# A change to a kernel

A Trainium2 kernel in raw Bass. Each change is traced through the code before it is run; then its result is given, and at the end why.

## The inputs

From the reference program:

~~~python
D_MODEL = 1024
BATCH = 1
SEQ = 256
DEPTH = 2
N_A_LAYERS = DEPTH // 2
N_B_LAYERS = DEPTH - N_A_LAYERS
N_DENSE = (DEPTH + 1) // 2
N_MOE = DEPTH // 2
CONV_K = 31
N_HEADS = 16
HEAD_DIM = D_MODEL // N_HEADS
MOBA_BLOCK = 256
MOBA_TOPK = 3
Q_CHUNK = 32
D_FF = ((8 * D_MODEL // 3 + 255) // 256) * 256
N_EXPERTS = 8
TOP_K_EXPERTS = 2
D_FF_EXPERT = 7 * D_MODEL // 2
ALPHA = (2.0 * DEPTH) ** 0.25
BETA = (8.0 * DEPTH) ** -0.25
LN_EPS = 1e-5
NEG_INF = -1e30
ADA_INIT = 0.5
DEPTH_2 = 1
CHUNK = 64
N_PREV_CHUNKS = 8
BAND = (N_PREV_CHUNKS + 1) * CHUNK
HEAD_DIM_2 = 64
N_HEADS_ATTN = 8
N_HEADS_RWKV = 8
D_ATTN = N_HEADS_ATTN * HEAD_DIM_2
D_RWKV = N_HEADS_RWKV * HEAD_DIM_2
REL_CLIP = 128
DECAY_LORA = 64
AAA_LORA = 64
MV_LORA = 32
GATE_LORA = 160
N_GROUPS = 4
EXPERTS_PER_GROUP = 8
N_EXPERTS_2 = N_GROUPS * EXPERTS_PER_GROUP
TOP_K_IN_GROUP = 2
D_EXPERT = 256
D_PLE = 256
DEEPNORM_ALPHA = (2 * DEPTH_2) ** 0.25
DEEPNORM_BETA = (8 * DEPTH_2) ** -0.25
Q0 = 0
def setup_inputs(seed=0):
    out = dict(first_inputs(seed))
    for name, value in second_inputs(seed + 1).items():
        if name != "x":
            out[name + "_2"] = value
    return out
def setup_inputs(seed=0):
    import zlib
    import numpy as np
    out = dict(_drawn_inputs(seed))
    spreads = {}
    factors = {'ada_b': 3.056,
     'conv_in_b': 4.486,
     'conv_dw_b': 4.397,
     'conv_norm_b': 5.362,
     'conv_out_b': 3.159,
     'kv_ada_b': 4.901,
     'router_b': 2.863,
     'rel_bias_2': 36.92,
     'decay_up_2': 7.658,
     'aaa_base_2': 6.919,
     'k_k_2': 54.183,
     'k_a_2': 8.0,
     'r_k_2': 3.43,
     'gn_g_2': 29.677,
     'gn_b_2': 38.956,
     'router_grp_bias_2': 8.0,
     'router_exp_bias_2': 21.713,
     'w_branch_attn_2': 2.682}
    for name, (base, spread) in spreads.items():
        noise = np.random.default_rng([zlib.crc32(name.encode()), seed]).standard_normal(out[name].shape)
        drawn = base * np.exp(spread * noise) if base else spread * noise
        out[name] = jnp.asarray(drawn.astype(out[name].dtype))
    for name, factor in factors.items():
        out[name] = (out[name] * factor).astype(out[name].dtype)
    return out
~~~

## The kernel

This version passes the check below. Parts that the changes do not touch are left out, as marked.

~~~python
import math
from contextlib import ExitStack
import concourse.bass as bass
from concourse import mybir
F32 = mybir.dt.float32
F32R = mybir.dt.float32r
I32 = mybir.dt.int32
ALU = mybir.AluOpType
ACT = mybir.ActivationFunctionType
AX = mybir.AxisListType.X
P = 128
UNIT = 2048
# ... lines 13 to 27 left out
    def mark(self, label, sem, value):
        self.marks[label] = (sem, value)
    def at(self, label):
        if label not in self.marks and not self.known:
            return self.sem("stored"), 1
        sem, value = self.marks.get(label) or self.known[label]
        return self.sem(sem), value
class Engine:
    def __init__(self, tally, eng, name):
        self.t, self.eng, self.name = tally, eng, name
        self.stage = "start"
        self.last = None
    def tick(self, label=None):
        name = f"{self.name} {self.stage}"
        self.t.count[name] = self.t.count.get(name, 0) + 1
        self.last = (name, self.t.count[name])
        if label:
            self.t.mark(label, *self.last)
        return self.t.sem(name)
    def own(self):
        return self.t.sem(self.last[0]), self.last[1]
# ... lines 49 to 61 left out
    at, n = {}, 0
# ... lines 63 to 68 left out
        at[name] = n
        n += rows
    return at, n
def block_pair(nc, A, out, known):
    D, S = 1024, A["x"].shape[1]
    KT, TT = D // P, S // P
# ... lines 75 to 87 left out
    def add(key, w, c0, cols=256, kt=KT, split=True, r0=0):
# ... lines 89 to 107 left out
    def down(j):
        add(("ffn2", j), w2, 0, D, 2, r0=256 * j)
        for _ in range(3):
            if late:
                key = late.pop(0)
# ... lines 113 to 177 left out
    at_unit = {u[0]: n for n, u in enumerate(units)}
# ... lines 179 to 181 left out
    with ExitStack() as ctx:
        T = Tally(nc, ctx, known)
# ... lines 184 to 192 left out
        Hh, Hl = sb("Hh", [P, KT, S], F32R), sb("Hl", [P, KT, S], F32R)
        g_at = nc.sbuf_base
        Gh, Gl = sb("Gh", [P, KT, S], F32R), sb("Gl", [P, KT, S], F32R)
        GhF = nc.alloc_sbuf_tensor_at("GhF", [P, KT, S], F32, offset=g_at)
        GlF = nc.alloc_sbuf_tensor_at("GlF", [P, KT, S], F32, offset=g_at + 4 * KT * S)
        tA, tB, tD, scr, tC = (sb(n, [P, KT, S]) for n in ("tA", "tB", "tD", "scr", "tC"))
        xg_hi = nc.alloc_sbuf_tensor_at("xg_hi", [P, 8, KT, P], F32R, offset=arena)
        xg_lo = nc.alloc_sbuf_tensor_at("xg_lo", [P, 8, KT, P], F32R, offset=arena + 4 * 8 * KT * P)
# ... lines 201 to 204 left out
        psel = nc.alloc_sbuf_tensor_at("psel", [P, TT, 8 * P], F32R, offset=uT_at)
        gb = sb("gb", [P, KT])
        ident = sb("ident", [P, P])
        means = sb("means", [P, P])
# ... lines 209 to 215 stand in the diff
        fold = sb("fold", [P, len(FOLDS), 2, KT])
        alibi = sb("alibi", [P, 3 * P])
        pr = sb("pr", [P, 4, 3 * P])
        prT = sb("prT", [P, 3, 3 * P])
        small = sb("small", [P, 4, 6])
        ones = sb("ones", [P, P])
        before = sb("before", [P, P])
# ... lines 223 to 225 left out
        EM, GM = 32, 4
# ... lines 227 to 231 left out
        XA2 = nc.alloc_sbuf_tensor_at("XA2", [P, HEADS2, 64], F32, offset=held[0])
# ... lines 233 to 238 left out
        RT = pr[:, :, :].rearrange("p a b -> p (a b)")[:, 0:12 * TT * EM].rearrange("p (r a e) -> p r a e", r=12, a=TT)
# ... lines 240 to 245 left out
        mask = sb("mask", [P, 9, GM])
# ... lines 247 to 254 left out
        def weights(n):
            key, split, kt, c, _ = units[n]
# ... lines 257 to 260 left out
        def landed(e, n):
# ... lines 262 to 264 left out
        def take(pe, job, group="A"):
            i = T.rot.get(group, 0)
            T.rot[group] = i + 1
            b = GROUPS[group][i % len(GROUPS[group])]
            if T.occupant.get(b):
                pe.eng.wait_ge(*T.at("ev " + T.occupant[b]))
            T.occupant[b] = job
            T.banks[job] = b
            return bank[b]
        def ps(job):
            return bank[T.known.get("bank", {}).get(job, 0)]
# ... lines 276 to 286 left out
        def col(name, kt, i=0):
            r = ROW[name] + i
            return cols[:, kt, r:r + 1]
        flat = lambda t: t[:, :, :].rearrange("p a b -> p (a b)")
        uF = flat(uT)
        rel = prT[0:HEADS2, 0, :]
        du, gu1, gu2 = (flat(scr)[:, 512 * i:512 * i + 512] for i in range(3))
        Q2, K2 = tD[:, 0:4, :], tD[:, 4:8, :]
        V2 = tC[:, 0:4, :].rearrange("p (a k) t -> p a (k t)", a=TT)
        MA = GlF[:, :, :]
        prF, prTF, sF, gF = flat(pr), flat(prT), flat(scr), flat(GhF)
        m_su, m_sl16, m_d16 = (alibi[:, P * i:P * i + P] for i in range(3))
# ... lines 299 to 310 stand in the diff
        rF = flat(relb)
# ... lines 312 to 320 stand in the diff
        hid = [flat(tC)[:, 1024 + 512 * i:1536 + 512 * i] for i in range(2)]
        p_in = uF[:, 0:512].rearrange("p (a d) -> p a d", a=TT)
        cpad = scr[:, 0, :].rearrange("p (k m) -> p k m", k=KT)
        pairs = [(0, p) for p in range(12)] + [(2, p) for p in range(4)] + [(1, p) for p in range(12)]
        at_pair = {p: n for n, p in enumerate(pairs)}
        def ada_row(pair):
            r = 2 + 2 * (at_pair[pair] % 3)
            return scr[:, r:r + 2, :].rearrange("p k t -> p (k t)")
        nxt = {"act": 0, "dve": 0}
        def split_hi(act, upto):
            while nxt["act"] <= min(upto, len(units) - 1):
# ... lines 332 to 335 left out
                key, split, kt, c, _ = units[n]
# ... lines 337 to 344 left out
        def split_lo(dve, upto):
            while nxt["dve"] <= min(upto, len(units) - 1):
                n = nxt["dve"]
                if units[n][4] is None:
                    break
                nxt["dve"] += 1
                key, split, kt, c, _ = units[n]
                if not split:
                    continue
                i = split_before[n]
                landed(dve, n)
                dve.eng.wait_ge(T.sem("hi_done"), i + 1)
                if i >= SPLIT:
                    dve.eng.wait_ge(T.sem("unit_done"), after_split(i - SPLIT) + 1)
                nc.vector.tensor_tensor(ring_lo[:, i % SPLIT, 0:kt * c], ring_raw[:, n % RAW, 0:kt * c],
                                        ring_hi[:, i % SPLIT, 0:kt * c].bitcast(F32),
                                        ALU.subtract).then_inc(T.sem("lo_done"), 1)
        split_units = [n for n, u in enumerate(units) if u[1]]
        after_split = lambda i: split_units[i]
        def attention(pe, name, heads, Q, K, V, between=None):
# ... lines 365 to 399 left out
            for j in range(pairs + 2):
# ... lines 401 to 403 left out
                    between(2 * j)
                    between(2 * j + 1)
                if 1 <= j <= pairs:
# ... lines 407 to 412 stand in the diff
            def job(name, body, waits=(), group="A"):
                b = take(pe, name, group)
                for label in waits:
                    pe.eng.wait_ge(*T.at(label))
                body(b).then_inc(pe.tick("mm " + name), 1)
            def each(n, one):
                def body(b):
                    for i in range(n):
# ... lines 421 to 445 stand in the diff
            def prod(l, rr):
                return each(8, lambda b, n: mm(b[chunk(n % 2), chunk(n // 2)], l(n // 2)[chunk(n % 2), :],
                                               rr(n // 2)[chunk(n % 2), :], start=True, stop=True))
            def tok(a):
                cs = slice(a * P, (a + 1) * P)
                for q, (name, src) in enumerate((("ktok", kt_), ("btok", bt_))):
                    job(f"{name} {a}", each(4, lambda b, i: nc.tensor.transpose(
                        b[:, i * P:(i + 1) * P], src[:, i, cs], ident[:, :])), group=f"q{q}")
            def outer(a, name, l, rr):
                cs = slice(a * P, (a + 1) * P)
# ... lines 456 to 481 left out
            def zv(a, q):
                n = f"{a} {q}"
                pe.eng.wait_ge(*T.at(f"Mak {n}"))
                pe.eng.wait_ge(*T.at("Vtok"))
# ... lines 486 to 627 left out
            y_s(3)
            state_u(3)
            y_u(1)
            for name, tile, w in (("gm", lambda k: yT[:, k, :], "y 1"), ("gv", lambda k: GhF[:, k, :], "y squared")):
# ... lines 632 to 673 stand in the diff
                    act.eng.wait_ge(*T.at(f"mm {name} {a}"))
                    if a:
                        act.eng.wait_ge(*T.at("mm S 1"))
                    run(dst, ps(f"{name} {a}")[:, :], ACT.Copy).then_inc(act.tick(f"ev {name} {a}"), 1)
# ... lines 678 to 695 left out
            def turn_x(a, q, o):
                n = f"{a} {q}"
                act.eng.wait_ge(*T.at(f"mm TR {n} {o}"))
                run(mT[q], ps(f"TR {n} {o}")[:, 0:256], ACT.Copy).then_inc(act.tick(f"ev TR {n} {o}"), 1)
# ... lines 700 to 703 left out
            def state_u(c):
                b0 = slice(64 * (c % 2), 64 * (c % 2) + 64)
                act.eng.wait_ge(*T.at(f"mm U {c}"))
                if c == 2:
                    act.eng.wait_ge(*T.at("mm yu 0"))
                run(U[b0, :], ps(f"U {c}")[b0, :], ACT.Copy).then_inc(act.tick(f"ev U {c}"), 1)
                T.mark(f"U {c}", *act.last)
            def y_out(a):
                act.eng.wait_ge(*T.at(f"mm yu {a}"))
                run(yT[:, :, a * P:(a + 1) * P], four(ps(f"ys {a}")[:, :]), ACT.Copy).then_inc(act.tick(f"ev ys {a}"), 1)
# ... lines 714 to 739 left out
            run(GhF[:, 0:4, :], yT, ACT.Square).then_inc(act.tick("y squared"), 1)
            for j in range(2):
                act.eng.wait_ge(*T.at(f"mm gv {j}"))
                run(GhF[:, 4 + 2 * j:6 + 2 * j, :], ps(f"gv {j}")[:, :].rearrange("p (k t) -> p k t", k=2),
                             ACT.Sqrt, scale=1.0 / 64, bias=eps[:, 1:2]).then_inc(act.tick(f"ev gv {j}"), 1)
# ... lines 745 to 806 stand in the diff
            by_head = lambda t, q: t.rearrange("p (i q) t -> p i q t", q=2)[:, :, q, :]
            def masked(a, q, job, dst, mask, n):
                label = f"{job} {a} {q}"
                dve.eng.wait_ge(*T.at("mm " + label))
                tt(dst, four(ps(label)[:, 0:4 * n]), mask, ALU.mult).then_inc(dve.tick("ev " + label), 1)
                T.mark(label, *dve.last)
            def strict(a):
                for q in range(2):
                    masked(a, q, "At", four(mAt[q]), half(m_su), 64)
                    dve.eng.wait_ge(*dve.own())
                    tt(four(mSt[q]), four(mAt[q]), half(m_d16), ALU.mult).then_inc(dve.tick(), 1)
# ... lines 818 to 821 left out
                for q in range(2):
                    tt(by_head(XA[a], q), four(mSt[q]), half(m_one), ALU.add).then_inc(dve.tick(f"TX {a} {q} 0"), 1)
# ... lines 824 to 827 left out
            def add(a, q, job, mark):
                x = by_head(XA[a], q)
                dve.eng.wait_ge(*T.at("mm " + job))
                tt(x, x, four(ps(job)[:, 0:256]), ALU.add).then_inc(dve.tick("ev " + job), 1)
                T.mark(f"TX {a} {q} {mark}", *dve.last)
            def off(a, q, o):
                tt(four(mSt[q]), four(mAt[q]), half((m_o32, m_o64)[o]), ALU.mult).then_inc(dve.tick(f"off {a} {q} {o}"), 1)
            def state_p(c):
                b0 = slice(64 * (c % 2), 64 * (c % 2) + 64)
                for q in range(2):
# ... lines 838 to 840 left out
                    tt(part(Pm), four(ps(f"P {c} {q}")[b0, 0:256]), part(ZV[c // 2]), ALU.add)                        .then_inc(dve.tick(f"ev P {c} {q}"), 1)
                T.mark(f"P {c}", *dve.last)
            def state_s(c):
# ... lines 844 to 846 left out
                tt(Sc, Sc, four(ps(f"S {c}")[:, 0:256]), ALU.add).then_inc(dve.tick(f"ev S {c}"), 1)
# ... lines 848 to 919 left out
        def moe_pe(pe, m, H):
            mm, eng, nm = nc.tensor.matmul, pe.eng, m.name
            U, SB = m.first, split_before[m.first]
# ... lines 923 to 1083 left out
        def moe_act(act, m):
            run, eng, nm = nc.scalar.activation, act.eng, m.name
            U, SB = m.first, split_before[m.first]
# ... lines 1087 to 1165 left out
        def moe_dve(dve, m):
            tt, ts, stt = nc.vector.tensor_tensor, nc.vector.tensor_scalar, nc.vector.scalar_tensor_tensor
            eng, nm, E = dve.eng, m.name, m.E
            U, SB = m.first, split_before[m.first]
            R = m.groups
            n_log = E + (R if R > 1 else 0)
            L, sel, sh = RT[:, 5, :, :], RT[:, 0, :, :], RT[:, 2, :, :]
# ... lines 1173 to 1251 left out
            for hf in range(2):
                cs = slice(512 * hf, 512 * hf + 512)
# ... lines 1254 to 1309 left out
            def hidden(n):
# ... lines 1311 to 1316 left out
                for e in range(512 // w):
                    cs = slice(e * w, (e + 1) * w)
# ... lines 1319 to 1467 left out
        def conv_dve(dve, blocks, done, count=None):
# ... lines 1469 to 1524 left out
        def softmax_rest(dve, name, heads, bias, lo, hi, between=None):
            tt, ts, stt = nc.vector.tensor_tensor, nc.vector.tensor_scalar, nc.vector.scalar_tensor_tensor
# ... lines 1527 to 1563 left out
        def _(eng):
# ... lines 1565 to 1571 left out
            flat = lambda ap: ap
# ... lines 1573 to 1628 left out
            def lora():
# ... lines 1630 to 1683 left out
        def _(eng):
# ... lines 1685 to 1721 left out
            pool.eng.wait_ge(*T.at("a1 done"))
            def keep_blocks(m, n):
                v = m.rearrange("p (b j) -> p b j", j=n)
                pool.eng.wait_ge(*pool.own())
                eng.affine_select(out=v, in_=v, compare_op=ALU.is_ge, fill=0.0, base=0,
                                            pattern=[[-n, P // n], [0, n]], channel_multiplier=1).then_inc(pool.tick(), 1)
                pool.eng.wait_ge(*pool.own())
                eng.affine_select(out=v, in_=v, compare_op=ALU.is_ge, fill=0.0, base=n - 1,
                                            pattern=[[n, P // n], [0, n]], channel_multiplier=-1).then_inc(pool.tick(), 1)
# ... lines 1731 to 1734 left out
            for k in range(2):
                b0 = slice(64 * k, 64 * k + 64)
                pool.eng.wait_ge(*pool.own())
                eng.tensor_copy(m_one[b0, :], ident[b0, b0]).then_inc(pool.tick(), 1)
            pool.eng.wait_ge(*pool.own())
            for m, sign, op, n in ((m_su, 1, ALU.is_gt, 64), (m_sl16, -1, ALU.is_gt, 16), (m_iu, 1, ALU.is_ge, 64)):
# ... lines 1741 to 1744 left out
                keep_blocks(m, n)
# ... lines 1746 to 1748 left out
            keep_blocks(m_d16, 16)
            pool.eng.wait_ge(*T.at("m1 psel read"))
            eng.memset(uT[:, :, PAD - 1:PAD], 0.0).then_inc(pool.tick("u padded again"), 1)
            pool.eng.wait_ge(*T.at("rel landed"))
# ... lines 1753 to 1761 stand in the diff
            eng.tensor_tensor(m_o64, m_o64, m_o32, ALU.subtract).then_inc(pool.tick(), 1)
            pool.eng.wait_ge(*pool.own())
            eng.tensor_tensor(m_o32, m_o32, m_d16, ALU.subtract).then_inc(pool.tick(), 1)
            for m in (m_o64, m_o32, m_d16):
                stack(m)
            T.mark("chunk masks", *pool.last)
        @block.tensor
        def _(eng):
            pe = Engine(T, eng, "pe")
            mm = nc.tensor.matmul
            def ready(n):
# ... lines 1773 to 1781 left out
            def columns(key, job, Xh, Xl, fresh=None):
                n = at_unit[key]
                kt, c = units[n][2], units[n][3]
                jobs = [job] if c <= 2 * P else [f"{job}.{i}" for i in range(c // (2 * P))]
                banks = [take(pe, i) for i in jobs]
                ready(n)
                wh, wl = weights(n)
                for blk in range(c // P):
                    o = banks[blk // 2][:, (blk % 2) * S:(blk % 2 + 1) * S]
                    for k in range(kt):
                        if fresh and blk == 0:
                            pe.eng.wait_ge(*T.at(f"hi {fresh} {k}"))
                            pe.eng.wait_ge(*T.at(f"lo {fresh} {k // 2}"))
                        cs = slice(blk * P, (blk + 1) * P)
                        mm(o, wh[:, k, cs], Xh[:, k, :], start=(k == 0), stop=False)
                        mm(o, wh[:, k, cs], Xl[:, k, :], start=False, stop=False)
                        last = mm(o, wl[:, k, cs], Xh[:, k, :], start=False, stop=(k == kt - 1))
                unit_end(last, n)
                for i in jobs:
                    T.mark("mm " + i, "unit_done", n + 1)
            def rows_of(key, job, Xh, Xl):
# ... lines 1803 to 1807 left out
                for t in range(TT):
                    o = b[:, t * c:(t + 1) * c]
                    ts = slice(t * P, (t + 1) * P)
# ... lines 1811 to 1932 left out
            def ffn_down(j):
# ... lines 1934 to 1938 left out
                for cb in range(KT):
                    cs = slice(cb * P, (cb + 1) * P)
# ... lines 1941 to 1977 left out
            pe.eng.wait_ge(*T.at("Hh wo"))
            pe.eng.wait_ge(*T.at("Hl wo"))
            for j in range(4):
                columns(("wo", j), f"wo {j}", Hh, Hl)
            ln_stats("ln2", tA, 0, 16)
            pe.stage = "m1"
            moe_pe(pe, m1, tD)
            rest_pe(pe, m1, tD)
            ln_stats("ln3", tA, 26, 16)
            pe.stage = "b2"
            ln_stats("ln4", tA, 0, 20)
            for j in range(8):
# ... lines 1990 to 1999 stand in the diff
            pe.eng.wait_ge(*T.at("Gl b2"))
            for j in range(2):
                columns(("wa", j), f"wa {j}", Gh[:, 0:4, :], Gh[:, 4:8, :])
            rwkv_pe(pe)
            for j in range(4):
                columns(("gb", j), f"gb {j}", Hh, Hl)
            pe.eng.wait_ge(*T.at("Gh wb"))
            pe.eng.wait_ge(*T.at("Gl wb"))
            for j in range(2):
                columns(("wb", j), f"wb {j}", Gh[:, 0:4, :], Gh[:, 4:8, :])
            keep_busy(18)
            pe.eng.wait_ge(*T.at("Hh mix"))
            pe.eng.wait_ge(*T.at("Hl mix"))
# ... lines 2013 to 2020 left out
            pe.eng.wait_ge(*T.at("p landed"))
# ... lines 2022 to 2035 left out
        def _(eng):
# ... lines 2037 to 2099 left out
            for j in range(4):
                act.eng.wait_ge(*T.at(f"normed conv {j}"))
                for k in (2 * j, 2 * j + 1):
                    run(tD[:, k, :], tA[:, k, :], ACT.Silu, bias=col("conv_norm_b", k),
                                 scale=col("conv_norm_g", k)).then_inc(act.tick(), 1)
# ... lines 2105 to 2110 left out
            def gated(l, v, key, job, bias=None):
                for j in range(4):
# ... lines 2113 to 2115 left out
                    for b in range(2):
                        k = 2 * j + b
                        run(tB[:, k, :], ps(f"{job} {j}")[:, b * S:(b + 1) * S], ACT.Identity,
                                     scale=mod(l, v, k), bias=gb[:, k:k + 1] if bias else 0.0).then_inc(act.tick(f"ev {job} {j}"), 1)
# ... lines 2120 to 2150 left out
            for i in range(4):
                act.eng.wait_ge(*T.at(f"ffn down {NP - 1}"))
                act.eng.wait_ge(*T.at("mods 0 5"))
                for b in range(2):
                    k = 2 * i + b
                    run(tB[:, k, :], ps(f"ffn acc {i}")[:, b * S:(b + 1) * S], ACT.Identity,
                                 scale=mod(0, 5, k)).then_inc(act.tick(f"ev ffn acc {i}"), 1)
# ... lines 2158 to 2178 left out
            for j in range(4):
                split_hi(act, at_unit[("q", j)] + 2)
                act.eng.wait_ge(*T.at(f"mm q {j}"))
                run(tD[:, 2 * j:2 * j + 2, :], ps(f"q {j}")[:, :].rearrange("p (k t) -> p k t", k=2),
                             ACT.Copy, scale=0.125).then_inc(act.tick(f"ev q {j}"), 1)
# ... lines 2184 to 2195 left out
            act.eng.wait_ge(*T.at("m1 done"))
            for k in range(KT):
                run(tD[:, k, :], tC[:, k, :], ACT.Identity, scale=mod(1, 5, k)).then_inc(act.tick(f"gated m1 {k}"), 1)
# ... lines 2199 to 2203 left out
            for j in range(8):
                split_hi(act, at_unit[("rw", j)] + 2)
# ... lines 2206 to 2208 left out
                if j >= 4:
                    act.eng.wait_ge(*T.at(f"mix {j - 4}"))
                run(uT[:, k:k + w, PAD:PAD + S],
                             ps(f"rw {j}")[:, 0:w * S].rearrange("p (k t) -> p k t", k=w), ACT.Copy).then_inc(act.tick(f"ev rw {j}"), 1)
            for j in range(2):
# ... lines 2214 to 2220 stand in the diff
                    act.eng.wait_ge(*T.at(f"mm {key} {j}"))
# ... lines 2222 to 2233 stand in the diff
            rwkv_act(act)
            act.stage = "b2 end"
            for j in range(4):
                split_hi(act, at_unit[("gb", j)] + 2)
                act.eng.wait_ge(*T.at(f"mm gb {j}"))
                act.eng.wait_ge(*T.at("y out"))
                run(tA[:, 2 * j:2 * j + 2, :], ps(f"gb {j}")[:, :].rearrange("p (k t) -> p k t", k=2),
                             ACT.Sigmoid).then_inc(act.tick(f"ev gb {j}"), 1)
            T.mark("gate b", *act.last)
            split_hi(act, at_unit[("wb", 1)] + 2)
# ... lines 2244 to 2257 left out
            for j in range(4):
                split_hi(act, at_unit[("pg", j)] + 2)
                act.eng.wait_ge(*T.at(f"mm pg {j}"))
                run(tB[:, 2 * j:2 * j + 2, :], ps(f"pg {j}")[:, :].rearrange("p (k t) -> p k t", k=2),
                             ACT.Sigmoid).then_inc(act.tick(f"ev pg {j}"), 1)
# ... lines 2263 to 2272 left out
        def _(eng):
            dve = Engine(T, eng, "dve")
            tt, ts, stt = nc.vector.tensor_tensor, nc.vector.tensor_scalar, nc.vector.scalar_tensor_tensor
            def halves_lo(name, dst, src, hi):
                for j in range(4):
                    s = slice(2 * j, 2 * j + 2)
                    dve.eng.wait_ge(*T.at(f"hi {name} {j}"))
                    tt(dst[:, s, :], src[:, s, :], hi[:, s, :].bitcast(F32), ALU.subtract).then_inc(dve.tick(), 1)
# ... lines 2281 to 2364 left out
            done = {}
# ... lines 2366 to 2455 left out
            for k in range(KT):
                dve.eng.wait_ge(*T.at(f"gated m1 {k}"))
                stt(tA[:, k, :], xT[:, k, :], ALPHA, tD[:, k, :], ALU.mult, ALU.add).then_inc(dve.tick(f"z ln3 {k}"), 1)
# ... lines 2459 to 2467 left out
            for j in range(8):
# ... lines 2469 to 2473 left out
                d = (tA if j < 4 else tB)[:, k:k + w, :]
                tt(d, u[:, :, PAD - 1:PAD - 1 + S], u[:, :, PAD:PAD + S], ALU.subtract).then_inc(dve.tick(), 1)
                dve.eng.wait_ge(*dve.own())
                for i in range(w):
                    blk = 2 * j + i
                    mu = (col("tok_mix_2", blk) if blk < 8 else col("tok_mix_2", blk - 8, 1) if blk < 14
# ... lines 2480 to 2488 stand in the diff
            softmax_rest(dve, "a2", HEADS2, lambda h, c0, w: (relb[:, h, P:S] if c0 == 0 else relb[:, h, :], None),
                         Gh[:, 4:8, :], Gh)
            T.mark("Gl b2", *dve.last)
            T.mark("a2 done", *dve.last)
            split_lo(dve, at_unit[("wa", 1)] + 2)
            dve.eng.wait_ge(*T.at("gate a"))
            for j in range(2):
                for i in range(2):
                    dve.eng.wait_ge(*T.at(f"mm wa {j}.{i}"))
                    k = 4 * j + 2 * i
                    tt(MA[:, k:k + 2, :], MA[:, k:k + 2, :],
                                ps(f"wa {j}.{i}")[:, :].rearrange("p (k t) -> p k t", k=2), ALU.mult).then_inc(dve.tick(f"ev wa {j}.{i}"), 1)
# ... lines 2501 to 2504 left out
            dve.eng.wait_ge(*T.at("gate b"))
            for j in range(2):
                split_lo(dve, at_unit[("wb", j)] + 2)
                for i in range(2):
# ... lines 2509 to 2513 left out
                    tt(tC[:, k:k + 2, :], tC[:, k:k + 2, :], MA[:, k:k + 2, :], ALU.add).then_inc(dve.tick(f"f mix {2 * j + i}"), 1)
# ... lines 2515 to 2529 left out
            for k in range(KT):
                stt(tA[:, k, :], xT[:, k, :], ALPHA2, tC[:, k, :], ALU.mult, ALU.add).then_inc(dve.tick(f"z ln6 {k}"), 1)
# ... lines 2532 to 2577 left out
~~~

## The check

Each version is built for the chip and then run in the instruction-level simulator with its race detector on. The run must end, and the outputs must be finite and agree with the reference within bounds. A version can fail by a data race, a semaphore race, a deadlock, NaN or inf, wrong values, a read of memory that it has not written, or a refusal by the build. The simulator fills memory that was never written with NaN and refuses most reads of bytes that still belong to an earlier tile.

## Change 1, to the kernel above

~~~diff
--- before.py
+++ after.py
@@ -209,7 +209,7 @@
         mh_at = nc.sbuf_base
         mh = sb("mh", [P, 8, P], F32R)
         stat = nc.alloc_sbuf_tensor_at("stat", [P, 2, S], F32, offset=mh_at)
-        turn2 = nc.alloc_sbuf_tensor_at("turn2", [P, 512], F32, offset=mh_at + 2048)
+        gg = nc.alloc_sbuf_tensor_at("gg", [P, 4, S], F32, offset=mh_at)[:, :, :]
         eps = sb("eps", [P, 2])
         warm = sb("warm", [P, 1])
         FOLDS = {"ffnin": (0, 0, 4, 3), "kv": (1, 2, 1, 0), "q": (1, 1, 1, 0), "m1": (2, 1, 4, 3)}
@@ -299,12 +299,13 @@
         m_o32, m_o64, m_d64 = prF[:, 1024:1152], prTF[:, 1024:1152], uF[:, 2048:2176]
         four = lambda t: t.rearrange("p (i n) -> p i n", i=4)
         bc4 = lambda m: m.unsqueeze(1).to_broadcast([P, 4, P])
-        rt_, kt_, bt_, at_ = tA[:, 0:4, :], tA[:, 4:8, :], tC[:, 4:8, :], tD[:, 0:4, :]
-        bonus, gg = tC[:, 0:4, :], tD[:, 4:8, :]
-        Vtok = tB[:, 4:8, :].rearrange("p (a k) t -> p a (k t)", a=TT)
+        rt_, kt_, bt_, at_ = tA[:, 0:4, :], tA[:, 4:8, :], tC[:, 4:8, :], tB[:, 4:8, :]
+        bonus = tB[:, 0:4, :]
+        wide, norms = GhF[:, 0:4, :], GhF[:, 4:8, :]
+        Vtok = scr[:, 0:4, :].rearrange("p (a k) t -> p a (k t)", a=TT)
         by_h = lambda t: t.rearrange("p (h t) -> p h t", h=HEADS2)
         ktok, btok, ZV1, Pm = (gF[:, 512 * i:512 * i + 512] for i in range(4))
-        XA = by_h(flat(tB)[:, 0:512]), XA2[:, :, :]
+        XA = by_h(flat(tD)[:, 0:512]), XA2[:, :, :]
         ArbT = by_h(uF[:, 0:1024]), ArbT2[:, :, :]
         ArkT = by_h(uF[:, 1024:2048]), ArkT2[:, :, :]
         ZV = ZV1, ZV2[:, :]
@@ -312,9 +313,9 @@
         mS = (prF[:, 0:256], prTF[:, 0:256]), (rF[:, 0:256], rF[:, 512:768])
         mAt = prF[:, 512:768], rF[:, 1024:1280]
         mSt = prTF[:, 512:768], rF[:, 1536:1792]
-        mT = stat[:, 0, :], turn2[:, 0:256]
+        mT = prF[:, 256:512], prF[:, 768:1024]
         half = lambda m: m[:, 0:64].unsqueeze(1).to_broadcast([P, 4, 64])
-        U, Sc = sF[:, 0:512], sF[:, 512:768].rearrange("p (i v) -> p i v", i=4)
+        U, Sc = flat(tD)[:, 1024:1536], flat(tD)[:, 1536:1792].rearrange("p (i v) -> p i v", i=4)
         yT = scr[:, 4:8, :]
         mh_hi, mh_lo = mh[:, 0:4, :], mh[:, 4:8, :]
         gate_act = [flat(tC)[:, 512 * i:512 * i + 512] for i in range(2)]
@@ -407,6 +408,43 @@
                     turned(j - 1)
                 if j >= 2:
                     values(j - 2)
+        def lora_pe(pe):
+            mm = nc.tensor.matmul
+            blk = lambda w, j, i: w[:, (2 * j + i) * P:(2 * j + i + 1) * P]
+            pe.eng.wait_ge(*T.at("lora landed"))
+            pe.eng.wait_ge(*T.at("tanh w"))
+            for j in range(2):
+                b = take(pe, f"zw {j}", "D")
+                for i in range(2):
+                    last = mm(b[:, i * S:(i + 1) * S], blk(du[0:64, :], j, i), tB[0:64, 7, :], start=True, stop=True)
+                last.then_inc(pe.tick(f"mm zw {j}"), 1)
+                b = take(pe, f"za {j}", "D")
+                for i in range(2):
+                    last = mm(b[:, i * S:(i + 1) * S], blk(du[64:P, :], j, i), tB[64:P, 4, :], start=True, stop=True)
+                last.then_inc(pe.tick(f"mm za {j}"), 1)
+        def gate_lora_pe(pe):
+            mm = nc.tensor.matmul
+            blk = lambda w, j, i: w[:, (2 * j + i) * P:(2 * j + i + 1) * P]
+            pe.eng.wait_ge(*T.at("sigmoid g"))
+            for j in range(2):
+                b = take(pe, f"gg {j}", "D")
+                for i in range(2):
+                    mm(b[:, i * S:(i + 1) * S], blk(gu1, j, i), tB[:, 5, :], start=True, stop=False)
+                    last = mm(b[:, i * S:(i + 1) * S], blk(gu2, j, i), tB[:, 6, :], start=False, stop=True)
+                last.then_inc(pe.tick(f"mm gg {j}"), 1)
+            for a in range(TT):
+                b = take(pe, f"vtok {a}", "D")
+                for i in range(4):
+                    last = nc.tensor.transpose(b[:, i * P:(i + 1) * P], tB[:, i, a * P:(a + 1) * P], ident[:, :])
+                last.then_inc(pe.tick(f"mm vtok {a}"), 1)
+        def head_sums_pe(pe, name, tile, ready):
+            pe.eng.wait_ge(*T.at("head mask"))
+            pe.eng.wait_ge(*T.at(ready))
+            for j in range(2):
+                b = take(pe, f"{name} {j}", "D")
+                for i in range(2):
+                    last = nc.tensor.matmul(b[:, i * S:(i + 1) * S], m_d64, tile[:, 2 * j + i, :], start=True, stop=True)
+                last.then_inc(pe.tick(f"mm {name} {j}"), 1)
         def rwkv_pe(pe):
             mm = nc.tensor.matmul
             pe.stage = "rwkv"
@@ -421,25 +459,6 @@
                         last = one(b, i)
                     return last
                 return body
-            pe.eng.wait_ge(*T.at("lora landed"))
-            for j in range(2):
-                blk = lambda w, i: w[:, (2 * j + i) * P:(2 * j + i + 1) * P]
-                job(f"zw {j}", each(2, lambda b, i: mm(b[:, i * S:(i + 1) * S], blk(du[0:64, :], i),
-                                                           tB[0:64, 7, :], start=True, stop=True)), ["tanh w"])
-                job(f"za {j}", each(2, lambda b, i: mm(b[:, i * S:(i + 1) * S], blk(du[64:P, :], i),
-                                                           tB[64:P, 4, :], start=True, stop=True)), ["mix 7"])
-                def gate(b, i):
-                    mm(b[:, i * S:(i + 1) * S], blk(gu1, i), tB[:, 5, :], start=True, stop=False)
-                    return mm(b[:, i * S:(i + 1) * S], blk(gu2, i), tB[:, 6, :], start=False, stop=True)
-                job(f"gg {j}", each(2, gate), ["sigmoid g"])
-            pe.eng.wait_ge(*T.at("chunk masks"))
-            for a in range(TT):
-                job(f"vtok {a}", each(4, lambda b, i: nc.tensor.transpose(
-                    b[:, i * P:(i + 1) * P], tB[:, i, a * P:(a + 1) * P], ident[:, :])), ["mix 7"])
-            for name, tile, w in (("ss", lambda k: tC[:, k, :], "k squared"), ("rk", lambda k: tC[:, k, :], "r k")):
-                for j in range(2):
-                    job(f"{name} {j}", each(2, lambda b, i: mm(b[:, i * S:(i + 1) * S], m_d64,
-                                                                   tile(2 * j + i), start=True, stop=True)), [w])
             pe.eng.wait_ge(*T.at("decayed"))
             f4 = lambda t: (lambda i: t[:, 64 * i:64 * i + 64])
             chunk = lambda cc: slice(64 * cc, 64 * cc + 64)
@@ -632,42 +651,51 @@
                 for j in range(2):
                     job(f"{name} {j}", each(2, lambda b, i: mm(b[:, i * S:(i + 1) * S], m_d64,
                                                                    tile(2 * j + i), start=True, stop=True)), [w])
-        def rwkv_act(act):
+        def shift_act(act):
             run = nc.scalar.activation
-            act.stage = "rwkv"
             act.eng.wait_ge(*T.at("mix 7"))
             run(tB[0:64, 7, :], tB[0:64, 4, :], ACT.Tanh).then_inc(act.tick("tanh w"), 1)
             run(tB[:, 5:7, :], tB[:, 5:7, :], ACT.Sigmoid).then_inc(act.tick("sigmoid g"), 1)
+        def lora_act(act):
+            run = nc.scalar.activation
             for j in range(2):
                 act.eng.wait_ge(*T.at(f"mm zw {j}"))
                 for i in range(2):
-                    run(tC[:, 2 * j + i, :], ps(f"zw {j}")[:, i * S:(i + 1) * S], ACT.Sigmoid,
+                    run(wide[:, 2 * j + i, :], ps(f"zw {j}")[:, i * S:(i + 1) * S], ACT.Sigmoid,
                                  bias=col("decay_base_2", 2 * j + i)).then_inc(act.tick(f"ev zw {j}"), 1)
                 act.eng.wait_ge(*T.at(f"mm za {j}"))
                 for i in range(2):
-                    run(tC[:, 4 + 2 * j + i, :], ps(f"za {j}")[:, i * S:(i + 1) * S], ACT.Sigmoid,
+                    run(bt_[:, 2 * j + i, :], ps(f"za {j}")[:, i * S:(i + 1) * S], ACT.Sigmoid,
                                  bias=col("aaa_base_2", 2 * j + i)).then_inc(act.tick(f"ev za {j}"), 1)
+            T.mark("w a", *act.last)
+        def gate_lora_act(act):
+            run = nc.scalar.activation
+            for j in range(2):
                 act.eng.wait_ge(*T.at(f"mm gg {j}"))
                 run(gg[:, 2 * j:2 * j + 2, :], ps(f"gg {j}")[:, :].rearrange("p (k t) -> p k t", k=2),
                              ACT.Copy).then_inc(act.tick(f"ev gg {j}"), 1)
-            T.mark("w a g", *act.last)
             for a in range(TT):
                 act.eng.wait_ge(*T.at(f"mm vtok {a}"))
                 run(Vtok[:, a, :], ps(f"vtok {a}")[:, :], ACT.Copy).then_inc(act.tick(f"ev vtok {a}"), 1)
             T.mark("Vtok", *act.last)
             act.eng.wait_ge(*T.at("k k_k"))
-            act.eng.wait_ge(*T.at("ld done"))
-            run(tC[:, 0:4, :], tD[:, 0:4, :], ACT.Square).then_inc(act.tick("k squared"), 1)
+            run(norms, at_, ACT.Square).then_inc(act.tick("k squared"), 1)
+        def norm_act(act):
             act.eng.wait_ge(*T.at("norm2"))
-            run(tC[:, 0:4, :], tC[:, 0:4, :], ACT.Sqrt).then_inc(act.tick("norm"), 1)
-            act.eng.wait_ge(*T.at("L done"))
-            act.eng.wait_ge(*T.at("mm wa 1.1"))
-            run(GhF[:, 0:4, :], four(uF[:, 0:1024]), ACT.Exp).then_inc(act.tick(), 1)
-            run(GhF[:, 4:8, :], four(uF[:, 0:1024]), ACT.Exp, scale=-1.0).then_inc(act.tick(), 1)
+            nc.scalar.activation(norms, norms, ACT.Sqrt).then_inc(act.tick("norm"), 1)
+        def decay_act(act):
+            run = nc.scalar.activation
+            act.eng.wait_ge(*T.at("mm rk 1"))
+            act.eng.wait_ge(*T.at("k normal"))
+            run(wide, four(uF[:, 0:1024]), ACT.Exp).then_inc(act.tick(), 1)
+            run(norms, four(uF[:, 0:1024]), ACT.Exp, scale=-1.0).then_inc(act.tick(), 1)
             run(four(uF[:, 1024:2048]), four(uF[:, 1024:2048]), ACT.Exp).then_inc(act.tick(), 1)
-            ends = GhF[:, 0:4, :].rearrange("p k (c t) -> p k c t", t=64)[:, :, :, 63]
+            ends = wide.rearrange("p k (c t) -> p k c t", t=64)[:, :, :, 63]
             act.eng.wait_ge(*act.own())
             run(eLC[:, :, :], ends, ACT.Copy).then_inc(act.tick("exps"), 1)
+        def rwkv_act(act):
+            run = nc.scalar.activation
+            act.stage = "rwkv"
             act.eng.wait_ge(*T.at("decayed"))
             def tok(a):
                 for name, dst in (("ktok", ktok), ("btok", btok)):
@@ -745,62 +773,77 @@
             T.mark("y std", *act.last)
             act.eng.wait_ge(*T.at("y out"))
             run(Gh[:, 0:4, :], yT, ACT.Copy).then_inc(act.tick("Gh wb"), 1)
-        def rwkv_dve(dve):
-            tt, ts, stt = nc.vector.tensor_tensor, nc.vector.tensor_scalar, nc.vector.scalar_tensor_tensor
-            dve.stage = "rwkv"
-            dve.eng.wait_ge(*T.at("w a g"))
+        def keys_dve(dve):
+            dve.eng.wait_ge(*T.at("mix 7"))
+            dve.eng.wait_ge(*T.at("mm za 1"))
+            dve.eng.wait_ge(*T.at("mm gg 1"))
+            for k in range(4):
+                nc.vector.tensor_scalar(at_[:, k, :], kt_[:, k, :], col("k_k_2", k), None, ALU.mult)\
+                    .then_inc(dve.tick(), 1)
+            T.mark("k k_k", *dve.last)
+        def decay_dve(dve):
+            dve.eng.wait_ge(*T.at("w a"))
             dve.eng.wait_ge(*T.at("routing constants"))
             for j in range(2):
                 s = slice(2 * j, 2 * j + 2)
-                ts(tC[:, s, :], tC[:, s, :], -math.exp(-0.5), None, ALU.mult).then_inc(dve.tick(), 1)
-            dve.eng.wait_ge(*T.at("mix 7"))
-            for k in range(4):
-                ts(tD[:, k, :], tA[:, 4 + k, :], col("k_k_2", k), None, ALU.mult).then_inc(dve.tick(), 1)
-            T.mark("k k_k", *dve.last)
+                nc.vector.tensor_scalar(wide[:, s, :], wide[:, s, :], -math.exp(-0.5), None, ALU.mult)\
+                    .then_inc(dve.tick(), 1)
             dve.eng.wait_ge(*dve.own())
             for k in range(4):
                 for c in range(4):
                     cs = slice(64 * c, 64 * c + 64)
                     nc.vector.tensor_tensor_scan(uF[:, 256 * k + 64 * c:256 * k + 64 * c + 64],
-                                                          ones[:, 0:64], tC[:, k, cs], 0.0, ALU.mult, ALU.add).then_inc(dve.tick(), 1)
+                                                          ones[:, 0:64], wide[:, k, cs], 0.0, ALU.mult, ALU.add).then_inc(dve.tick(), 1)
             dve.eng.wait_ge(*dve.own())
-            tt(four(uF[:, 1024:2048]), four(uF[:, 0:1024]), tC[:, 0:4, :], ALU.subtract).then_inc(dve.tick("L done"), 1)
-            T.mark("ld done", *dve.last)
+            nc.vector.tensor_tensor(four(uF[:, 1024:2048]), four(uF[:, 0:1024]), wide, ALU.subtract)\
+                .then_inc(dve.tick("L done"), 1)
+        def mixed_key_dve(dve):
+            ts, stt = nc.vector.tensor_scalar, nc.vector.scalar_tensor_tensor
+            dve.eng.wait_ge(*dve.own())
+            for k in range(4):
+                ts(wide[:, k, :], bt_[:, k, :], 1.0, col("k_a_2", k), ALU.subtract, ALU.mult).then_inc(dve.tick(), 1)
+            dve.eng.wait_ge(*dve.own())
+            for k in range(4):
+                stt(kt_[:, k, :], wide[:, k, :], 1.0, kt_[:, k, :], ALU.add, ALU.mult).then_inc(dve.tick(), 1)
+            dve.eng.wait_ge(*dve.own())
+            for k in range(4):
+                stt(wide[:, k, :], kt_[:, k, :], col("r_k_2", k), rt_[:, k, :], ALU.mult, ALU.mult).then_inc(dve.tick(), 1)
+            T.mark("r k", *dve.last)
+        def norm2_dve(dve):
             for j in range(2):
                 dve.eng.wait_ge(*T.at(f"mm ss {j}"))
-                ts(tC[:, 2 * j:2 * j + 2, :], ps(f"ss {j}")[:, :].rearrange("p (k t) -> p k t", k=2),
+                nc.vector.tensor_scalar(norms[:, 2 * j:2 * j + 2, :], ps(f"ss {j}")[:, :].rearrange("p (k t) -> p k t", k=2),
                             1e-24, None, ALU.max).then_inc(dve.tick(f"ev ss {j}"), 1)
             T.mark("norm2", *dve.last)
+        def normal_dve(dve, j):
+            s = slice(2 * j, 2 * j + 2)
             dve.eng.wait_ge(*T.at("norm"))
-            nc.vector.reciprocal(tC[:, 0:4, :], tC[:, 0:4, :]).then_inc(dve.tick(), 1)
+            nc.vector.reciprocal(norms[:, s, :], norms[:, s, :]).then_inc(dve.tick(), 1)
             dve.eng.wait_ge(*dve.own())
-            tt(tD[:, 0:4, :], tD[:, 0:4, :], tC[:, 0:4, :], ALU.mult).then_inc(dve.tick(), 1)
+            nc.vector.tensor_tensor(at_[:, s, :], at_[:, s, :], norms[:, s, :], ALU.mult).then_inc(dve.tick(), 1)
+            T.mark("k normal", *dve.last)
             dve.eng.wait_ge(*dve.own())
-            for k in range(4):
-                ts(tC[:, k, :], tC[:, 4 + k, :], 1.0, col("k_a_2", k), ALU.subtract, ALU.mult).then_inc(dve.tick(), 1)
+            nc.vector.tensor_tensor(bt_[:, s, :], bt_[:, s, :], at_[:, s, :], ALU.mult).then_inc(dve.tick(), 1)
+        def bonus_dve(dve):
+            dve.eng.wait_ge(*T.at("Vtok"))
+            for j in range(2):
+                s = slice(2 * j, 2 * j + 2)
+                dve.eng.wait_ge(*T.at(f"mm rk {j}"))
+                nc.vector.tensor_tensor(bonus[:, s, :], bonus[:, s, :], ps(f"rk {j}")[:, :].rearrange("p (k t) -> p k t", k=2),
+                            ALU.mult).then_inc(dve.tick(f"ev rk {j}"), 1)
+        def decayed_dve(dve):
+            tt, stt = nc.vector.tensor_tensor, nc.vector.scalar_tensor_tensor
+            dve.eng.wait_ge(*T.at("exps"))
             dve.eng.wait_ge(*dve.own())
-            tt(tC[:, 4:8, :], tC[:, 4:8, :], tD[:, 0:4, :], ALU.mult).then_inc(dve.tick(), 1)
-            dve.eng.wait_ge(*dve.own())
-            for k in range(4):
-                stt(tA[:, 4 + k, :], tC[:, k, :], 1.0, tA[:, 4 + k, :], ALU.add, ALU.mult).then_inc(dve.tick(), 1)
-            dve.eng.wait_ge(*dve.own())
-            for k in range(4):
-                stt(tC[:, k, :], tA[:, 4 + k, :], col("r_k_2", k), tA[:, k, :], ALU.mult, ALU.mult).then_inc(dve.tick(), 1)
-            T.mark("r k", *dve.last)
-            dve.eng.wait_ge(*dve.own())
-            dve.eng.wait_ge(*T.at("exps"))
-            tt(rt_, rt_, GhF[:, 0:4, :], ALU.mult).then_inc(dve.tick(), 1)
-            tt(kt_, kt_, GhF[:, 4:8, :], ALU.mult).then_inc(dve.tick(), 1)
-            tt(bt_, bt_, GhF[:, 4:8, :], ALU.mult).then_inc(dve.tick(), 1)
+            tt(rt_, rt_, wide, ALU.mult).then_inc(dve.tick(), 1)
+            tt(kt_, kt_, norms, ALU.mult).then_inc(dve.tick(), 1)
+            tt(bt_, bt_, norms, ALU.mult).then_inc(dve.tick(), 1)
             stt(at_.rearrange("p k t -> p (k t)"), at_.rearrange("p k t -> p (k t)"), -1.0,
                          uF[:, 1024:2048], ALU.mult, ALU.mult).then_inc(dve.tick(), 1)
             T.mark("decayed", *dve.last)
-            for j in range(2):
-                s = slice(2 * j, 2 * j + 2)
-                dve.eng.wait_ge(*T.at(f"mm rk {j}"))
-                dve.eng.wait_ge(*T.at("mm rk 1"))
-                tt(tC[:, s, :], tB[:, s, :], ps(f"rk {j}")[:, :].rearrange("p (k t) -> p k t", k=2),
-                            ALU.mult).then_inc(dve.tick(f"ev rk {j}"), 1)
+        def rwkv_dve(dve):
+            tt, ts, stt = nc.vector.tensor_tensor, nc.vector.tensor_scalar, nc.vector.scalar_tensor_tensor
+            dve.stage = "rwkv"
             nc.vector.memset(Sc, 0.0).then_inc(dve.tick("S 0"), 1)
             dve.eng.wait_ge(*T.at("chunk masks"))
             dve.eng.wait_ge(*T.at("ev vtok 1"))
@@ -1753,9 +1796,13 @@
             eng.tensor_copy(rel[:, 0:P - 1], rel[:, P - 1:P].to_broadcast([HEADS2, P - 1])).then_inc(pool.tick("rel ready"), 1)
             pool.eng.wait_ge(*T.at("z ln3 7"))
             eng.memset(gu2, 0.0).then_inc(pool.tick("gu2 cleared"), 1)
+            pool.eng.wait_ge(*T.at("shifted"))
+            eng.memset(m_d64, 1.0).then_inc(pool.tick(), 1)
+            keep_blocks(m_d64, 64)
+            T.mark("head mask", *pool.last)
             pool.eng.wait_ge(*T.at("a2 done"))
             pool.eng.wait_ge(*T.at("Gh b2"))
-            for m, n in ((m_o32, 32), (m_o64, 64), (m_d64, 64)):
+            for m, n in ((m_o32, 32), (m_o64, 64)):
                 eng.memset(m, 1.0).then_inc(pool.tick(), 1)
                 keep_blocks(m, n)
             pool.eng.wait_ge(*pool.own())
@@ -1990,10 +2037,16 @@
                 columns(("rw", j), f"rw {j}", Hh, Hl, None if j else "b2")
             for j in range(2):
                 rows_of(("v2", j), f"v2 {j}", Hh, Hl)
-            for key in ("q2", "k2"):
-                for j in range(2):
-                    columns((key, j), f"{key} {j}", Hh, Hl)
-            for j in range(4):
+            lora_pe(pe)
+            columns(("q2", 0), "q2 0", Hh, Hl)
+            gate_lora_pe(pe)
+            columns(("q2", 1), "q2 1", Hh, Hl)
+            head_sums_pe(pe, "ss", norms, "k squared")
+            for j in range(2):
+                columns(("k2", j), f"k2 {j}", Hh, Hl)
+            columns(("ga", 0), "ga 0", Hh, Hl)
+            head_sums_pe(pe, "rk", wide, "r k")
+            for j in range(1, 4):
                 columns(("ga", j), f"ga {j}", Hh, Hl)
             attention(pe, "a2", HEADS2, Q2, K2, V2)
             pe.eng.wait_ge(*T.at("Gh b2"))
@@ -2214,7 +2267,10 @@
                 split_hi(act, at_unit[("v2", j)] + 2)
                 act.eng.wait_ge(*T.at(f"mm v2 {j}"))
                 run(V2[:, :, 256 * j:256 * j + 256], bank_view(ps(f"v2 {j}")), ACT.Copy).then_inc(act.tick(f"ev v2 {j}"), 1)
+                if j == 0:
+                    shift_act(act)
             T.mark("a2 v", *act.last)
+            lora_act(act)
             for key, dst, sc in (("q2", Q2, 0.125), ("k2", K2, 1.0)):
                 for j in range(2):
                     split_hi(act, at_unit[(key, j)] + 2)
@@ -2222,12 +2278,19 @@
                     run(dst[:, 2 * j:2 * j + 2, :],
                                  ps(f"{key} {j}")[:, :].rearrange("p (k t) -> p k t", k=2), ACT.Copy, scale=sc).then_inc(act.tick(f"ev {key} {j}"), 1)
                     T.mark(f"a2 {key[0]}T {j}", *act.last)
+                    if key == "q2" and j == 0:
+                        gate_lora_act(act)
+                    if key == "k2" and j == 0:
+                        norm_act(act)
             for j in range(4):
                 split_hi(act, at_unit[("ga", j)] + 2)
                 act.eng.wait_ge(*T.at(f"mm ga {j}"))
                 run(MA[:, 2 * j:2 * j + 2, :], ps(f"ga {j}")[:, :].rearrange("p (k t) -> p k t", k=2),
                              ACT.Sigmoid).then_inc(act.tick(f"ev ga {j}"), 1)
+                if j == 1:
+                    decay_act(act)
             T.mark("gate a", *act.last)
+            act.eng.wait_ge(*T.at("decayed"))
             softmax_exp(act, "a2", HEADS2, Gh)
             T.mark("Gh b2", *act.last)
             split_hi(act, at_unit[("wa", 1)] + 2)
@@ -2480,9 +2543,24 @@
                           else col("tok_mix_2", 0, 2))
                     stt(d[:, i, :], d[:, i, :], mu, u[:, i, PAD:PAD + S], ALU.mult, ALU.add).then_inc(dve.tick(f"mix {j}"), 1)
             T.mark("shifted", *dve.last)
-            for key, n in (("v2", 2), ("q2", 2), ("k2", 2), ("ga", 4)):
-                for j in range(n):
-                    split_lo(dve, at_unit[(key, j)] + 2)
+            split_lo(dve, at_unit[("v2", 0)] + 2)
+            split_lo(dve, at_unit[("v2", 1)] + 2)
+            split_lo(dve, at_unit[("q2", 0)] + 2)
+            keys_dve(dve)
+            decay_dve(dve)
+            split_lo(dve, at_unit[("q2", 1)] + 2)
+            norm2_dve(dve)
+            split_lo(dve, at_unit[("k2", 0)] + 2)
+            mixed_key_dve(dve)
+            split_lo(dve, at_unit[("k2", 1)] + 2)
+            normal_dve(dve, 0)
+            split_lo(dve, at_unit[("ga", 0)] + 2)
+            normal_dve(dve, 1)
+            split_lo(dve, at_unit[("ga", 1)] + 2)
+            bonus_dve(dve)
+            split_lo(dve, at_unit[("ga", 2)] + 2)
+            decayed_dve(dve)
+            split_lo(dve, at_unit[("ga", 3)] + 2)
             dve.eng.wait_ge(*T.at("bias landed"))
             nc.vector.memset(relb[0:64, :, 3 * 64:4 * 64], NEG).then_inc(dve.tick(), 1)
             dve.eng.wait_ge(*dve.own())
~~~

### Trace

1. Hunks in order.
- Line 212: `turn2` goes. `gg` becomes a [P,4,S] F32 tensor at `mh_at`.
- Views: `at_` moves to tB[4:8], `bonus` to tB[0:4], `Vtok` to scr[0:4], `XA[0]` to tD columns 0:512, `U`/`Sc` to tD columns 1024:1792, `mT` to prF. New `wide` and `norms` are the halves of GhF.
- PE: `lora_pe`, `gate_lora_pe` and `head_sums_pe` (group "D") leave `rwkv_pe` and sit among the b2 projections.
- ACT and DVE: `rwkv_act` and `rwkv_dve` lose their first halves to helpers called among the evacuations and `split_lo` calls. ACT waits on "decayed" before `softmax_exp`.
- Pool: `m_d64` is built after "shifted" and marked "head mask".

2. Sizes. `mh` is 8·128·4 = 4096 bytes per partition; `gg` is 4·256·4 = 4096, so it fits exactly and covers `stat`. The two `mT` slices are prF 256:512 and 768:1024. `mS` has 0:256, `mAt` 512:768, `m_o32` 1024:1152, all disjoint. `U` ends at 1536, `Sc` at 1792, inside tD's 2048. No SBUF growth.

3. Do `gg` writes meet live `mh` or `stat` bytes? ACT writes after "mm gg 0". PE reaches that after the m1 matmuls and the ln4 statistics, and the rw columns needed normalised Hh/Hl. `stat` was formerly `mT[0]`; that use moved to prF. The next ln statistics come after the mix. Any use inside the omitted y lines is not visible.

4. tB[4:8]. Mixing leaves v in tB[0:4], w/a inputs in tB[4], gate inputs in tB[5:7]. `shift_act` waits "mix 7", puts tanh in tB[0:64,7] and sigmoid in place. Can `keys_dve` overwrite them early? It waits "mm za 1" and "mm gg 1"; PE issues zw 0, za 0, zw 1, za 1, q2 0, gg 0, gg 1, and the Trainium skill's TensorE page says matmuls complete in program order, so every reader is done. The tanh and sigmoid feed those matmuls. Closed.

5. scr[0:4]. `du` is 0:512, `gu1` 512:1024, `gu2` 1024:1536. `Vtok` a=0 covers du, a=1 covers gu1. ACT waits `mm vtok {a}`, issued after gg 1, so both weights have been read. `yT` is scr[4:8], past `Vtok`; gu2 is also finished by then. The lora weights previously stayed in scr through attention, so attention cannot be using those columns.

6. GhF. `wide` is first written after "mm zw 0". Values by order: sigmoid, scaled, scan input, subtract input, then `mixed_key_dve` begins with `dve.own()`, whose count covers the subtract. Its result "r k" is read by PE in rk; `decay_act` overwrites only after "mm rk 1". `norms`: Square after "k k_k"; `ss` matmuls after "k squared"; `norm2_dve` writes half j after `mm ss {j}`; Sqrt after "norm2"; both `normal_dve` calls after "norm". "k normal" is marked twice. When scalar is built, the mark comes from the known table, whose last value is j=1 at the at_ multiply, the last reader of norms. Exp therefore waits for both halves.

7. Does "L done" still order Exp's read of uF? The wait was removed, but "k normal" is a later DVE tick on the counted DVE stream, after the subtract and after an `own` wait in `mixed_key_dve`. Closed. uF 0:2048 itself: DVE scans after its mixes, which read ACT's rw writes. `m_d64` at 2048:2176 is written by Pool after "shifted" and is disjoint.

8. Old Exp waited "mm wa 1.1" to protect Gh from its own writes. "decayed" now precedes attention, so does `rwkv_act` write ktok into GhF[0:2] while wa reads Gh? ACT waits `mm ktok 0`, and `rwkv_pe` comes after both wa columns on PE. In-order completion protects Gh. `ZV1` and `Pm` follow later matmuls. The opposite hazard, softmax_exp overwriting wide before `decayed_dve` reads it, is closed by `act.eng.wait_ge(*T.at("decayed"))`; DVE's own softmax writes, over norms, follow its `own` wait after the `relb` memset.

9. bt_, kt_, rt_ across attention. `bt_` is tC[4:8], V2 is tC[0:4]. `mixed_key_dve` reads the raw aaa value in `bt_` before `normal_dve` multiplies it; the mixed key uses it correctly. k_k is taken from `kt_` before it is altered. `decayed_dve` has `own` after bonus. "w a" is marked after ev za 1, so bt_ is complete. `bonus` multiplies v in place after "Vtok", hence after the transposes.

10. tD. XA[0], U and Sc replace Q2/K2 after attention. Sc's memset follows `softmax_rest` and the "mm wa" waits on DVE; wa follows all score matmuls on PE. Ordered. The `S 0` tick remains.

11. Can the interleaving deadlock?
- First trip: ACT evacuates v2 0, then needs mix 7; DVE's rw work needs hi up to v2 1, split earlier by ACT. DVE then does lo through q2 0 and q2 1.
- `split_lo(q2 0 + 2)`, taking the units in call order, needs hi of k2 0, made by ACT after `lora_act`. That needs only PE lora, which needs "tanh w" and the v2 units. PE q2 0 then gg follow without DVE's keys.
- keys → k k_k → ACT Square → PE ss after q2 1 → norm2 → ACT Sqrt after k2 0. DVE gave lo k2 0 and k2 1 by then.
- Late: PE ga 0 then rk needs "r k"; ga 0's lo was split before `mixed_key_dve`. ACT hi ga 3 precedes `decay_act`. DVE passes normal 1 and bonus before `split_lo(ga 2 + 2)`, whose hi needs `decay_act`, already satisfiable. decayed needs exps only. No cycle.

12. PSUM group "D": `take` waits the occupant's `ev` label. Even one bank works: zw/za evacuations precede gg; gg, vtok evacuate in PE order; ss is evacuated by DVE before rk. rk is evacuated by `bonus_dve`, before attention. GROUPS is in omitted lines, so D's presence is not visible.

13. Legality: fp32 matmuls on GhF with fp32 `m_d64`, ACT reading PSUM, DVE with one PSUM input. "head mask": Pool's memset, then two affine_selects each after `pool.own()`; `m_d64` was dropped from the later loop, so the mask is not rewritten under PE. "chunk masks" no longer guards head sums, but "head mask" does; the y sums run after it and keep the same bytes.

14. Weighing. Every moved value has a writer before its reader and a reader's wait before its overwriter. Riskiest is GhF, shared by wide/norms, softmax output and ktok: closed by the "decayed" wait before `softmax_exp` and by `mm ktok` following wa. Residual risk lies in omitted lines (GROUPS, y stage, scratch in attention). The forecast is a pass.

Verdict before the run: it passes the check (chance of passing: 82 in 100).

### Result

The version passed the check. It also gave the right result on a Trainium2 chip.

## Why change 1 passed

A near version deadlocked:

~~~text
DeadlockException: Deadlock detected!
simulate(): machine quiescent with 6 timeline(s) still parked — deadlock:
  Core 0: DVE waits for ACT, ACT waits for DVE.
  The program has branches, so an instruction said to be still to come may never run.
  Core 0: DVE is stuck at I-23802 (EventSemaphore, just before kernel.py:360): hi_done (Sem111) is 409 and must be >= 410. ACT I-20381 (Activation, kernel.py:344) would add 1, but comes 2 instructions after I-20378, where ACT is stuck; 118 more instructions would add to it.
[cut]
~~~

From that version to this one:

~~~diff
--- before.py
+++ after.py
@@ -669,6 +669,4 @@
                                  bias=col("aaa_base_2", 2 * j + i)).then_inc(act.tick(f"ev za {j}"), 1)
             T.mark("w a", *act.last)
-            act.eng.wait_ge(*T.at("k k_k"))
-            run(norms, at_, ACT.Square).then_inc(act.tick("k squared"), 1)
         def gate_lora_act(act):
             run = nc.scalar.activation
@@ -681,4 +679,6 @@
                 run(Vtok[:, a, :], ps(f"vtok {a}")[:, :], ACT.Copy).then_inc(act.tick(f"ev vtok {a}"), 1)
             T.mark("Vtok", *act.last)
+            act.eng.wait_ge(*T.at("k k_k"))
+            run(norms, at_, ACT.Square).then_inc(act.tick("k squared"), 1)
         def norm_act(act):
             act.eng.wait_ge(*T.at("norm2"))
~~~

The tightest place is where ACT and DVE alternate between splitting weights and computing RWKV keys. DVE reaches `split_lo(dve, at_unit[("q2", 0)] + 2)` before `keys_dve(dve)`. In call order that split reaches unit k2 0. Its `hi_done` comes from ACT's `split_hi(act, at_unit[(key, j)] + 2)` at q2 0, which follows `lora_act(act)`. So nothing in `lora_act` may wait on `keys_dve`. In this version it waits only on `mm zw` and `mm za`, which PE issues without the keys.

`act.eng.wait_ge(*T.at("k k_k"))` sits at the end of `gate_lora_act`, called after q2 0 is evacuated. By then ACT has issued the missing hi split, so DVE can pass and run the keys once `mm gg 1` is done.

The near version had that wait at the end of `lora_act`. ACT then waited for "k k_k", marked in `keys_dve`, while DVE stood before it in `split_lo`. The message shows DVE waiting for `hi_done` 410 at 409, and the missing Activation I-20381 behind I-20378, where ACT is stuck. The message does not name the label of I-20378, but it says that ACT waits for DVE, and the only lines that differ are the "k k_k" wait, which DVE's keys answer, and the Square behind it. The rule comes from the code: each engine runs its waits in program order, and the two streams must not each need the other's later instruction.

The trace in hindsight. The forecast was right. Step 11 decided it: it found that the hi of k2 0 is "made by ACT after `lora_act`" and that this helper "needs only PE lora", which is exactly what the near version broke. It did not spell out where the Square's "k k_k" wait stands, though its chain has that Square after the keys. Step 12 left the contents of GROUPS open, and steps 3 and 14 left the omitted y lines and attention scratch open; the pass settles these for the simulator's run, and the chip gave the right result too.

To carry over. When work is interleaved between two in-order engine streams that also feed each other a prefetch, place each new cross-engine wait after the prefetch its producer needs to reach that point. Walk both streams in call order, counting the units each split call covers.
